# A change to a kernel

A Trainium2 kernel in Tile for eight cores. Each change is traced through the code before it is run; then its result is given, and at the end why.

## The inputs

From the reference program:

~~~python
D_MODEL = 1024
BATCH = 1
SEQ = 256
DEPTH = 2
GRID_W = 64
CTX_LEN = 256
HEAD_DIM = 64
ATTN_WIDTH = D_MODEL // 2
N_Q_HEADS = ATTN_WIDTH // HEAD_DIM
N_KV_HEADS = 2
Q_GROUP = N_Q_HEADS // N_KV_HEADS
KV_WIDTH = N_KV_HEADS * HEAD_DIM
ATTN_SCALE = HEAD_DIM ** -0.5
Q_BLOCK = 128
ROPE_THETA = 10000.0
POOL_WINDOWS = (2, 4, 8, 16)
POOL_WIDTH = D_MODEL - ATTN_WIDTH
POOL_GROUP_DIM = POOL_WIDTH // len(POOL_WINDOWS)
IN_A_WIDTH = ATTN_WIDTH + 2 * KV_WIDTH + POOL_WIDTH
OUT_A_WIDTH = ATTN_WIDTH + POOL_WIDTH
CHUNK = 128
GMLP_WIDTH = D_MODEL
GMLP_GROUPS = 8
GMLP_GROUP_DIM = GMLP_WIDTH // GMLP_GROUPS
D_FF = 2816
N_MOD = 9
EPS = 1e-6
N_EVEN = (DEPTH + 1) // 2
N_ODD = DEPTH // 2
kernel_name = "hybrid_attn_pool_gmlp_dit_trunk"
_drawn_inputs = setup_float32
def setup_float32(seed: int = 0) -> dict:
    key = jax.random.key(0)
    ks = jax.random.split(key, 20)
    f32 = jnp.float32
    def nrm(k, shape, fan_in):
        return jax.random.normal(k, shape, f32) * (fan_in ** -0.5)
    def gain(k, shape):
        return 1.0 + 0.05 * jax.random.normal(k, shape, f32)
    return {
        "x": jax.random.normal(ks[0], (BATCH, SEQ, D_MODEL), f32),
        "c": jax.random.normal(ks[1], (BATCH, D_MODEL), f32),
        "ctx": jax.random.normal(ks[2], (BATCH, CTX_LEN, D_MODEL), f32),
        "c_ctx": jax.random.normal(ks[3], (D_MODEL,), f32),
        "w_mod": 0.5 * nrm(ks[4], (DEPTH, D_MODEL, N_MOD * D_MODEL), D_MODEL),
        "b_mod": 0.01 * jax.random.normal(ks[5], (DEPTH, N_MOD * D_MODEL), f32),
        "norm_g": gain(ks[6], (DEPTH, 3, D_MODEL)),
        "ffn_w13": nrm(ks[7], (DEPTH, 2, D_MODEL, 2 * D_FF), D_MODEL),
        "ffn_w2": nrm(ks[8], (DEPTH, 2, D_FF, D_MODEL), D_FF),
        "w_in_a": nrm(ks[9], (N_EVEN, D_MODEL, IN_A_WIDTH), D_MODEL),
        "qk_norm_g": gain(ks[10], (N_EVEN, 2, HEAD_DIM)),
        "pool_w": nrm(ks[11], (N_EVEN, len(POOL_WINDOWS), POOL_GROUP_DIM, POOL_GROUP_DIM), POOL_GROUP_DIM),
        "pool_scale": gain(ks[12], (N_EVEN, POOL_WIDTH)),
        "w_out_a": nrm(ks[13], (N_EVEN, OUT_A_WIDTH, D_MODEL), OUT_A_WIDTH),
        "w_in_c": nrm(ks[14], (N_ODD, D_MODEL, 2 * GMLP_WIDTH), D_MODEL),
        "v_norm_g": gain(ks[15], (N_ODD, GMLP_WIDTH)),
        "w_sp": nrm(ks[16], (N_ODD, GMLP_GROUPS, CHUNK, CHUNK), CHUNK),
        "b_sp": gain(ks[17], (N_ODD, GMLP_GROUPS, CHUNK)),
        "w_out_c": nrm(ks[18], (N_ODD, GMLP_WIDTH, D_MODEL), GMLP_WIDTH),
    }
def setup_float32(seed=0):
    import zlib
    import numpy as np
    out = dict(_drawn_inputs(seed))
    spreads = {}
    factors = {'ctx': 5.028,
     'b_mod': 3.738,
     'qk_norm_g': 8.0,
     'pool_scale': 5.628,
     'v_norm_g': 5.251,
     'b_sp': 5.528}
    for name, (base, spread) in spreads.items():
        noise = np.random.default_rng([zlib.crc32(name.encode()), seed]).standard_normal(out[name].shape)
        drawn = base * np.exp(spread * noise) if base else spread * noise
        out[name] = __import__('jax').numpy.asarray(drawn.astype(out[name].dtype))
    for name, factor in factors.items():
        out[name] = (out[name] * factor).astype(out[name].dtype)
    return out
def setup_inputs():
    return {k: jnp.asarray(v).astype(jnp.bfloat16) for k, v in setup_float32(0).items()}
~~~

## The kernel

This version passes the check below. Parts that the changes do not touch are left out, as marked.

~~~python
import numpy as np
import ml_dtypes
from concourse import mybir, bass
from concourse.masks import make_identity
from concourse.libnrt import PhysicalAddress, get_dma_mask_from_physical, logical_to_physical_core_id
BF = mybir.dt.bfloat16
F32 = mybir.dt.float32
AX = ("core_a", "core_b", "hbm")
ACT = mybir.ActivationFunctionType
ALU = mybir.AluOpType
XAX = mybir.AxisListType.X
EPS = 1e-6
D = 1024
DFF = 352
MG = ((0, 2, 3), (0, 5, 4), (1, 0, 9))
# ... lines 16 to 28 left out
def _tables():
    half, grid = 32, 64
    inv = 10000.0 ** (-np.arange(0, half, 2, dtype=np.float32) / half)
# ... lines 32 to 61 left out
class Kern:
    def __init__(self, tc, ins, out):
        self.tc, self.nc, self.ins, self.out = tc, tc.nc, ins, out
# ... lines 65 to 86 left out
    def mod_xchg(self, i):
        tc, nc, cc = self.tc, self.nc, self.cc
        sem = self.sems.pop(0)
        src, dst = self.msrc[i], self.mdst[i]
        _, _, n = MG[i]
# ... lines 92 to 124 left out
    def build(self):
        tc, nc = self.tc, self.nc
        with tc.sbuf_pool(name="w", bufs=1) as self.wp, tc.sbuf_pool(name="s", bufs=1) as self.sb, \
                tc.psum_pool(name="ps", bufs=2) as self.ps:
            sb = self.sb
            stages = ["f0", "at", "f1", "f2", "gm", "f3"]
            self.ag, self.agb, self.st, self.sts = {}, {}, {}, {}
            AGS = [("f0", b) for b in ("C0", "C1", "X0", "X1")] + [("at", b) for b in ("C0", "C1", "X0", "X1")]
            AGS += [(s, b) for s in ("f1", "f2", "gm", "f3") for b in ("X0", "X1")]
            shared = []
            home = {("f1", "X0"): ("f0", "C0"), ("f1", "X1"): ("f0", "C1"), ("f2", "X0"): ("f0", "X0"), ("f2", "X1"): ("f0", "X1"),
                    ("gm", "X0"): ("at", "C0"), ("gm", "X1"): ("at", "C1"), ("f3", "X0"): ("at", "X0"), ("f3", "X1"): ("at", "X1")}
            for s, b in AGS:
# ... lines 138 to 143 left out
                if s != "f0":
                    self.st[s, b] = sb.tile([128, 8, 1], F32, name=f"st_{s}{b}")
                    self.sts[s, b] = sb.tile([128, 1], F32, name=f"sts_{s}{b}")
                    shared.append(self.st[s, b][:])
            self.st0 = [sb.tile([128, 8, 2], F32, name=f"st0{i}") for i in range(2)]
            self.recs = [sb.tile([128, 8, 128], BF, name=f"rec{i}") for i in range(4)]
            self.parts = [sb.tile([128, 8, 128], BF, name=f"part{i}") for i in range(4)]
            self.vst = {b: sb.tile([128, 8, 1], F32, name=f"vst{b}") for b in ("X0", "X1")}
            self.fin_t = {b: self.recs[2 + t] for t, b in enumerate(("X0", "X1"))}
            self.msrc = [sb.tile([128, n, 2], F32, name=f"msrc{n}") for _, _, n in MG]
            self.mdst = [sb.tile([128, n, 2], F32, name=f"mdst{n}") for _, _, n in MG]
# ... lines 155 to 158 left out
            with tc.collective(replica_groups=[list(range(8))], shared_outs=shared, sems=57) as cc:
# ... lines 160 to 165 left out
                srcs = [t[:] for d in (self.agb, self.sts, self.vsum, self.vsum0) for t in d.values()] + [t[:] for t in self.parts + self.msrc]
                cc.wait_inc(self.lsem, self.ninc, acquire_for_writing=srcs, block_collective=True)
    def dma_start(self, out, in_):
        d = self.nc.sync.dma_start(out=out, in_=in_)
        if self.gate_on:
            self.tc.add_manual_dep(d.ins, self.gate_on.ins.name, mybir.DependencyInfo(mybir.DependencyClass.Sync, mybir.DependencyReason.DATA), reason="load after exchange")
# ... lines 172 to 175 left out
    def psm(self, shape, dt=F32, tag="m", name=None):
        return self.ps.tile(shape, dt, tag=tag, name=name or "psm", bufs=2 if tag in ("psD", "m") else 1)
    def loads(self):
        nc, sb, ins, tc = self.nc, self.sb, self.ins, self.tc
# ... lines 180 to 205 left out
        def act_loads(gate):
            d = aq.dma_start(out=self.cs[:], in_=cs_d[:])
            tc.add_manual_dep(d.ins, gate.ins.name, mybir.DependencyInfo(mybir.DependencyClass.Sync, mybir.DependencyReason.DATA), reason="load after exchange")
# ... lines 209 to 243 left out
        def lmodc(i):
            L, j0, nj = MG[i]
# ... lines 246 to 277 left out
            self.pw = sb.tile([128, 128], BF, name="pw")
            nc.gpsimd.memset(self.pw[:, 0:64], 0.0)
            pwv = ins["pool_w"][0].rearrange("g a b -> (g a) b")
            q.dma_start(out=self.pw[:, 64:128], in_=pwv[bass.ds(g * 128, 128), bass.ds((pid % 2) * 64, 64)])
            self.woA = self.wp.tile([128, D], BF, name="woA")
            for h in range(2):
                q.dma_start(out=self.woA[0:64, h * 512:(h + 1) * 512], in_=ins["w_out_a"][0][bass.ds(pid * 64, 64), bass.ds(cols[h], 512)])
                q.dma_start(out=self.woA[64:128, h * 512:(h + 1) * 512], in_=ins["w_out_a"][0][bass.ds(pid * 64 + 512, 64), bass.ds(cols[h], 512)])
            lmodc(1)
            l13(0, 1)
            lmodc(2)
            l2(0, 1)
            l13(1, 0)
            l2(1, 0)
            self.depth = 2
            self.wC = self.wp.tile([128, 8, 256], BF, name="wC")
            wc = ins["w_in_c"][0].rearrange("(k p) (h c) -> p k h c", p=128, h=2)
            for h in (1, 0):
                for k in (0, 4):
                    q.dma_start(out=self.wC[:, k:k + 4, h * 128:(h + 1) * 128], in_=wc[:, k:k + 4, h, bass.ds(pid * 128, 128)])
            self.wsp = sb.tile([128, 128], BF, name="wsp")
            q.dma_start(out=self.wsp[:], in_=ins["w_sp"][0, 0])
            self.bsp = sb.tile([128, 128], BF, name="bsp")
            q.dma_start(out=self.bsp[:], in_=ins["b_sp"][0, 0].partition_broadcast(128))
            self.woC = self.wp.tile([128, D], BF, name="woC")
            for h in range(2):
                q.dma_start(out=self.woC[:, h * 512:(h + 1) * 512], in_=ins["w_out_c"][0][:, bass.ds(cols[h], 512)])
        self.more = more
        self.late = lambda: (l13(1, 1), l2(1, 1))
    def mods(self, i, js):
        nc = self.nc
        for j in js:
            p = self.psm([128, 2], name="pmod")
            for k in range(8):
                nc.tensor.matmul(p[:], lhsT=self.wm[i, j][:, k, :], rhs=self.sc[:, :, k], start=k == 0, stop=k == 7)
            m = self.sb.tile([128, 2], F32, name=f"mod{i}{j}")
            self.m[i, j] = m[:]
            nc.vector.tensor_scalar(m[:], p[:], self.vT[:, i * 9 + j:i * 9 + j + 1], None, ALU.add)
    def modc(self, i, p=None, ts=None):
        nc = self.nc
        n = MG[i][2]
        p = p or self.psm([128, n, 2], name="pmodc")
        for t in ts or range(n):
            for k in range(8):
                nc.tensor.matmul(p[:, t, :], lhsT=self.wmc[i][:, k, t * 128:(t + 1) * 128], rhs=self.sc[:, :, k], start=k == 0, stop=k == 7)
        return p
    def modc_k(self, i, p, ks):
        n = MG[i][2]
        for k in ks:
# ... lines 327 to 333 stand in the diff
        L, j0, n = MG[i]
        m = self.sb.tile([128, n, 2], F32, name=f"mod_{i}")
        nc.vector.tensor_tensor(m[:], self.mdst[i][:], self.vT[:, L * 9 + j0:L * 9 + j0 + n].unsqueeze(2).broadcast_to([128, n, 2]), ALU.add)
        for t in range(n):
            self.m[L, j0 + t] = m[:, t, :]
        for nn in ((1,), (2,), (0, 1, 2))[i]:
            self.mkG(L, nn)
    def mkG(self, i, n):
        js, jh = 3 * n + 1, 3 * n
        g = self.sb.tile([128, 2], F32, name=f"G{i}{n}")
        self.nc.vector.tensor_scalar(g[:], self.m[i, js], 1.0, self.vT[:, 18 + i * 3 + n:19 + i * 3 + n], ALU.add, ALU.mult)
        self.G[i, n] = g
    def mkgate(self, i, j, half, ws=(0,)):
        for w in ws:
            t = self.sb.tile([128, 128], BF, name=f"dg{i}{j}{w}")
            self.nc.gpsimd.tensor_scalar(t[:], self.idb[:], self.m[i, j][:, w:w + 1], 0.5 if half else 1.0, ALU.mult, ALU.mult)
            self.gate[i, j, w] = t
    def shiftcol(self, s, blk, i, n):
        w = 1 if blk[0] == "C" else 0
        self.nc.gpsimd.tensor_copy(out=self.agb[s, blk][:, 128:129], in_=self.m[i, 3 * n][:, w:w + 1])
    def stat(self, s, blk):
        nc = self.nc
        p = self.psm([128, 1], name="pst")
        nc.tensor.matmul(p[:], lhsT=self.sq[s, blk][:], rhs=self.oneb[:], start=True, stop=True)
        nc.vector.tensor_scalar(self.sts[s, blk][:], p[:], EPS / 8, None, ALU.add)
        self.gather(self.sts[s, blk], self.st[s, blk])
    def rstd_of(self, s, blk, now=True):
        ss = self.ss[s, blk] = self.sb.tile([128, 1], F32, tag="ss", bufs=3, name="ss")
        self.nc.vector.tensor_reduce(ss[:], self.st[s, blk][:].rearrange("p a b -> p (a b)"), XAX, ALU.add)
        if now:
            self.rstd_pow(s, blk)
    def rstd_pow(self, s, blk):
        r = self.sb.tile([128, 1], F32, name=f"rstd_{s}{blk}")
        self.nc.gpsimd.tensor_tensor(r[:], self.ss[s, blk][:], self.mhalf[:, 0:1], ALU.pow)
        self.rstd[s, blk] = r
    def rowb(self, s, blk):
        nc = self.nc
        p = self.psm([128, 128], name="prb")
        nc.tensor.matmul(p[:], lhsT=self.rstd[s, blk][:].broadcast_to([128, 128]), rhs=self.idf[:], start=True, stop=True)
        rb = self.sb.tile([128, 128], F32, tag="rb", bufs=5, name="rb")
        nc.scalar.copy(out=rb[:], in_=p[:])
        self.rb[s, blk] = rb[:]
    def table(self, func):
        self.nc.scalar.activation(self.dmy[:, 1:2], self.dmy[:, 0:1], func)
    def up_mm(self, s, blk, i, f, which, ms=(0, 1, 2)):
        nc = self.nc
        h = self.ag[s, blk]
        w = self.w13[i, f]
        off = 0 if which == "A" else DFF
        for m in ms:
            tag = f"ps{which}" + ("2" if m == 2 else "")
            key = (s, blk, tag)
            if key not in self.upps:
                self.upps[key] = self.psm([128, 1 if m == 2 else 2, 130], tag=tag, name=tag)
            p = self.upps[key]
            for k in range(8):
                c = k * 704 + off + m * 128
                n = 96 if m == 2 else 128
                nc.tensor.matmul(p[0:n, m % 2, 0:129], lhsT=w[:, c:c + n], rhs=h[:, k, 0:129], start=k == 0, stop=k == 7)
    def evA(self, s, blk):
        nc, sb = self.nc, self.sb
        rb = self.rb[s, blk].unsqueeze(1)
        ta = sb.tile([128, 3, 128], F32, tag="ta", bufs=2, name="ta")
        s1 = sb.tile([128, 3, 128], BF, tag="s1", bufs=2, name="s1")
        sab = sb.tile([128, 3], F32, tag="sab", bufs=2, name="sab")
        for a, b in ((0, 2), (2, 3)):
            pa = self.upps[s, blk, ("psA", "psA2")[a // 2]]
            n = 96 if a == 2 else 128
            nc.vector.tensor_copy(out=sab[0:n, a:b], in_=pa[0:n, :, 128])
            nc.vector.tensor_tensor(ta[0:n, a:b], pa[0:n, :, 0:128], rb[0:n].broadcast_to([n, b - a, 128]), ALU.mult)
            for m in range(a, b):
                nc.scalar.activation(s1[0:n, m, :], ta[0:n, m, :], ACT.Silu, bias=sab[0:n, m:m + 1])
        self.s1[s, blk] = s1
    def flush(self):
        for key in list(self.last_hid):
            self.last_hid.pop(key)()
    def ffn_up(self, s, blk, i, f, mid=None, late=None):
        nc, sb = self.nc, self.sb
        if self.late_fn:
            for g in self.late_fn:
                g()
            self.late_fn = None
        self.flush()
        if (s, blk) not in self.s1:
            first = (0, 1) if s == "f0" else (0, 1, 2)
            self.up_mm(s, blk, i, f, "A", first)
            if (s, blk) not in self.rb:
                self.rowb(s, blk)
# ... lines 422 to 428 stand in the diff
        tb = sb.tile([128, 3, 128], F32, tag="tb", bufs=2, name="tb")
# ... lines 430 to 444 stand in the diff
        self.last_hid[s, blk] = lambda: st(2, pb2)
        self.late_fn = late
    def out_ev(self, s, blk, mm, after=None):
        nc = self.nc
        part = self.parts[self.nrs % 4]
        rec = self.recs[self.nrs % 4]
        self.nrs += 1
        sem = self.sems.pop(0)
        tags = {("f0", "C1"): ("psA", "psA2", "psB"), ("at", "X1"): ("psB", "psB2")}.get((s, blk), ("psD", "psD", "psA2") if s in ("f1", "f2", "f3") else ("psD", "psD"))
        split = len(tags) == 3
        ms = (range(4), range(4, 6), range(6, 8)) if split else (range(4), range(4, 8))
        ps = [(self.psm([128, len(m), 128], tag=t, name="psD"), m) for t, m in zip(tags, ms)]
        if len(mm) > 1:
            mm[0](ps)
        for half in range(2):
            grp = ps[1:] if half else ps[:1]
# ... lines 461 to 467 stand in the diff
                after()
                after = None
        self.rec[s, blk] = rec
    def down(self, s, blk, i, f, after=None):
        nc = self.nc
        hid, w2 = self.hid[s, blk], self.w2[i, f]
        def one(p, ms, k):
            for m in ms:
                nc.tensor.matmul(p[:, m - ms[0], :], lhsT=w2[0:96 if k == 2 else 128, k, m * 128:(m + 1) * 128], rhs=hid[k // 2][0:96 if k == 2 else 128, k % 2, :], start=k == 0 and m == ms[0], stop=k == 2 and m == ms[-1])
        def first(ps):
            one(*ps[0], 0)
            late, self.late_fn = self.late_fn, None
            if late:
                late[0]()
            self.last_hid.pop((s, blk), lambda: None)()
            one(*ps[0], 1)
# ... lines 484 to 492 stand in the diff
        p = self.psm([128, 128], tag=tag, name="py")
        for n, t in enumerate(self.xs[blk]):
            nc.tensor.matmul(p[:], lhsT=self.idb[:], rhs=t, start=n == 0, stop=False)
        rec = self.rec[s, blk]
        for r in range(8):
            nc.tensor.matmul(p[:], lhsT=self.gate[i, j, w][:], rhs=rec[:, r, :], start=False, stop=r == 7)
        self.yp[blk] = p
    def ag_send(self, blk, ns, i, n):
        w = 1 if blk[0] == "C" else 0
        a = self.agb[ns, blk]
        self.nc.scalar.activation(a[:, 0:128], self.yp[blk][:], ACT.Copy, scale=self.G[i, n][:, w:w + 1])
        self.gather(a, self.ag[ns, blk])
        sq = self.sb.tile([128, 128], BF, tag="sq", bufs=3, name="sq")
        self.nc.scalar.activation(sq[:], self.yp[blk][:], ACT.Square)
        self.sq[ns, blk] = sq
    def resid(self, blk):
        nc = self.nc
        t = self.sb.tile([128, 2, 128], BF, tag=f"xs{blk}", bufs=2, name=f"xs{blk}")
        nc.vector.tensor_copy(out=t[:, 0, :], in_=self.yp[blk][:])
        nc.vector.tensor_tensor(t[:, 1, :], self.yp[blk][:], t[:, 0, :], ALU.subtract)
        self.xs[blk] = (t[:, 0, :], t[:, 1, :])
    def fin(self, s, blk, i, j, ns, gi, gn):
        def mid():
            self.red(s, blk, i, j, ns)
            self.ag_send(blk, ns, gi, gn)
        def late0():
            self.stat(ns, blk)
        def late1():
            if blk[0] == "X":
                self.resid(blk)
        return mid, (late0, late1)
    def warm(self, n, tag="m"):
        p = self.psm([128, 128], tag=tag, name="pwarm")
        for _ in range(n):
            self.nc.tensor.matmul(p[:], lhsT=self.idb[:], rhs=self.idb[:], start=True, stop=True)
    def body(self):
        nc, sb, tc = self.nc, self.sb, self.tc
        self.m, self.G, self.gate, self.xs, self.xG = {}, {}, {}, {}, {}
        self.ss, self.last_hid = {}, {}
        self.rstd, self.rb, self.upps, self.hid, self.rec, self.sq, self.s1, self.yp = {}, {}, {}, {}, {}, {}, {}, {}
        B4 = ("X0", "X1", "C0", "C1")
        self.slot = {b: t for t, b in enumerate(B4)}
        self.loads()
        self.oneb = sb.tile([128, 1], BF, name="oneb")
        nc.vector.memset(self.oneb[:], 1.0 / D)
        self.mhalf = sb.tile([128, 4], F32, name="mhalf")
        nc.vector.memset(self.mhalf[:], -0.5)
        for b, a in self.agb.items():
            nc.gpsimd.memset(a[:, 129:130], 0.0)
# ... lines 542 to 544 left out
        self.sc = sb.tile([128, 2, 8], BF, name="sc")
        nc.scalar.activation(self.sc[:], self.craw[:], ACT.Silu)
        pv = self.psm([128, 32], BF, name="pv")
        self.sq0 = sb.tile([128, 4, 128], BF, name="sq0")
        def load_x(t, blk):
            p = self.psm([128, 128], BF, tag="psD", name="pxt")
# ... lines 551 to 557 left out
        def stat0(i):
            pst = self.psm([128, 2], name="pst0")
# ... lines 560 to 566 left out
            for a, b in cols:
                nc.gpsimd.tensor_tensor(r4[:, a:b], s4[:, a:b], self.mhalf[:, a:b], ALU.pow)
        def scale0(blk):
            w = 1 if blk[0] == "C" else 0
            return nc.vector.tensor_scalar(self.agb["f0", blk][:, 0:128], self.xs[blk][0], self.G[0, 0][:, w:w + 1], None, ALU.mult)
        def send0(blk):
            self.shiftcol("f0", blk, 0, 0)
            self.gather(self.agb["f0", blk], self.ag["f0", blk])
        self.vsum0 = {}
        nc.vector.tensor_copy(out=self.idf[:], in_=self.idb[:])
        self.warm(15, "psB")
        for t in range(2):
            load_x(t, B4[t])
        self.load_ctx()
        self.warm(6, "psB")
        stat0(0)
        self.warm(4, "psB")
        nc.tensor.transpose(pv[:], self.vrow[:], self.idb[0:32, 0:32])
        self.vT = sb.tile([128, 32], F32, name="vT")
        nc.vector.tensor_copy(out=self.vT[:], in_=pv[:])
        self.mods(0, (1,))
        self.mkG(0, 0)
        self.warm(12, "psB")
        scale0("X0")
        self.mods(0, (0,))
        gate = self.gate_on = scale0("X1")
        send0("X0")
        send0("X1")
        self.warm(14, "psB")
        for t in (2, 3):
            load_x(t, B4[t])
        rstd0(0, ((0, 1), (1, 2)))
        for b in ("C0", "C1"):
            scale0(b)
            send0(b)
        self.warm(8, "psB")
        stat0(1)
        for t, blk in enumerate(B4):
            self.rstd["f0", blk] = r4[:, t:t + 1]
        self.more()
        self.act_loads(gate)
        self.attn_prep()
        up = lambda s, b, i, f, h=(None, None): self.ffn_up(s, b, i, f, *h)
        self.up_mm("f0", "X0", 0, 0, "A")
        self.rowb("f0", "X0")
        self.evA("f0", "X0")
        for n, t in ((2, "psA"), (1, "psA2")):
            self.upps["f0", "X1", t] = self.psm([128, n, 130], tag="psD", name="psA")
        self.up_mm("f0", "X1", 0, 0, "A")
# ... lines 616 to 629 stand in the diff
        self.mkgate(0, 2, True)
        for b in B4[:2]:
            self.shiftcol("at", b, 0, 1)
        up("f0", "C0", 0, 0, self.fin("f0", "X0", 0, 2, "at", 0, 1))
        self.shsend(0)
        self.mkgate(0, 2, True, (1,))
        for b in B4[2:]:
            self.shiftcol("at", b, 0, 1)
        self.up_mm("f0", "C1", 0, 0, "A")
        self.flush()
        self.evA("f0", "C1")
        self.down("f0", "C0", 0, 0)
        up("f0", "C1", 0, 0, self.fin("f0", "X1", 0, 2, "at", 0, 1))
        self.down("f0", "C1", 0, 0, lambda: self.rstd_of("at", "X0"))
        mid, late = self.fin("f0", "C0", 0, 2, "at", 0, 1)
        mid()
        self.swb["X"] = self.shiftW(0, 0, self.wA, 0, 192, "swbX", "psB2")
        self.proj_qkv("X0")
        [g() for g in late]
        self.rstd_of("at", "X1")
        self.proj_z("X0")
        self.proj_rope("X0")
        self.proj_qkv("X1")
        self.proj_p("X0")
        self.proj_z("X1", False)
        mid, late = self.fin("f0", "C1", 0, 2, "at", 0, 1)
        mid()
        self.proj_sq("X1")
        self.proj_rope("X1")
        self.swb["C"] = self.shiftW(0, 1, self.wA, 64, 192, "swbC", "psB")
        self.table(ACT.Exp)
        self.warm(3)
        [g() for g in late]
        self.proj_p("X1")
        self.projB("X0")
        self.rstd_of("at", "C0")
        self.proj_pool()
        self.projT("X0")
        pv2 = self.psm([128, 32], BF, name="pv2")
        nc.tensor.transpose(pv2[:], self.vrow2[:], self.idb[0:32, 0:32])
        self.vT2 = sb.tile([128, 32], F32, name="vT2")
        nc.vector.tensor_copy(out=self.vT2[:], in_=pv2[:])
        self.projV("X0")
# ... lines 673 to 679 stand in the diff
        self.rstd_of("at", "C1")
        self.kv_p("C0")
        self.projT2("X1")
        self.kv_mm("C1", "psA2")
# ... lines 684 to 689 stand in the diff
        nc.scalar.copy(out=self.dT[:], in_=self.pd[:])
        self.warm(5, "psB2")
        self.attend_a()
        self.kvB("C1")
        self.kvT("C1", "m")
        self.warm(4, "psB2")
        self.nm1 = sb.tile([128, 1], F32, name="nm1")
        nc.vector.tensor_reduce(self.nm1[:], self.P["X0"][:, 0:384], XAX, ALU.max, negate=True)
        self.kv_v("C1")
        self.modc_send(1, p1)
        self.attend()
        self.modc_fin(1)
        self.mkgate(0, 5, False)
        for b in ("X0", "X1"):
            self.shiftcol("f1", b, 0, 2)
        self.late()
        self.warm(14)
        p2 = self.psm([128, 9, 2], tag="psB", name="pmodc")
        self.modc_k(2, p2, range(0, 6))
        mid, late = self.fin("at", "X0", 0, 5, "f1", 0, 2)
        mid()
        self.warm(6, "psA2")
        [g() for g in late]
        self.red("at", "X1", 0, 5, "f1", "psD")
        self.ag_send("X1", "f1", 0, 2)
# ... lines 715 to 725 stand in the diff
            self.down(s, "X0", i, f, (lambda: self.rstd_of(s, "X1")) if prev else None)
            fill()
            if nxt:
                up(s, "X1", i, f, self.fin(s, "X0", i, gj, *nxt))
                if nxt[0] == "gm":
                    self.table(GELU)
                self.down(s, "X1", i, f, lambda: self.rstd_of(nxt[0], "X0"))
            else:
                up(s, "X1", i, f)
        def fill():
            self.modc_fin(2)
            self.mkgate(0, 8, True)
            self.shsend(1)
            for b in ("X0", "X1"):
                self.shiftcol("f2", b, 1, 0)
        ffn("f1", 0, 1, None, 0, 2, 8, ("f2", 1, 0), fill)
        def fill():
            self.mkgate(1, 2, True)
            for b in ("X0", "X1"):
                self.shiftcol("gm", b, 1, 1)
        ffn("f2", 1, 0, ("f1", 0, 8), 1, 0, 2, ("gm", 1, 1), fill)
        self.gm_prep()
        self.gm_in("X0")
        gelu_u = self.gm_u("X0")
        self.gm_v("X0")
        self.gm_vn("X0")
        mid, late = self.fin("f2", "X1", 1, 2, "gm", 1, 1)
        self.warm(8)
        mid()
        gelu_u()
        self.warm(6, "psA2")
        late[0]()
        self.gm_sp("X0")
        self.warm(8, "psA2")
        self.gm_out("X0")
        self.rstd_of("gm", "X1")
        late[1]()
        self.mkgate(1, 5, False)
        for b in ("X0", "X1"):
            self.shiftcol("f3", b, 1, 2)
        self.gm_in("X1")
        gelu_u = self.gm_u("X1")
        self.gm_v("X1")
        self.gm_vn("X1")
        self.warm(6, "psA2")
        mid, late = self.fin("gm", "X0", 1, 5, "f3", 1, 2)
        mid()
        gelu_u()
        self.warm(6, "psA2")
        late[0]()
        self.gm_sp("X1")
        self.warm(8, "psA2")
        self.gm_out("X1", lambda: self.rstd_of("f3", "X0"))
# ... lines 779 to 782 left out
        ffn("f3", 1, 1, ("gm", 1, 5), 1, 2, 8, None, lambda: None)
        def last(b, t):
            p = self.psm([128, 128], name="py")
# ... lines 786 to 795 left out
        self.down("f3", "X1", 1, 1)
        last("X1", 1)
    def attn_prep(self):
# ... lines 799 to 801 left out
        for b in range(2):
            cb = self.cs[:, b, 0, :].unsqueeze(1).broadcast_to([128, 2, 64])
            nc.gpsimd.tensor_tensor(self.Ct[:, b], cb, self.qkg[:], ALU.mult)
            for a in range(2):
# ... lines 806 to 808 left out
                for y in range(2):
                    nc.gpsimd.tensor_tensor(sv[:, :, y], cv[:, :, y], gv[:, :, 1 - y], ALU.mult)
# ... lines 811 to 822 left out
        for b in ("C0", "C1", "X0", "X1"):
# ... lines 824 to 833 left out
    def shiftW(self, i, w, wt, c0, c1, name, tag):
        nc = self.nc
        p = self.psm([128, c1 - c0], tag=tag, name="psw")
        for k in range(8):
            nc.tensor.matmul(p[:], lhsT=self.sh[i][:, k, w:w + 1].broadcast_to([128, 128]), rhs=wt[:, k, c0:c1], start=k == 0, stop=k == 7)
        t = self.sb.tile([128, c1 - c0], F32, name=name)
        nc.scalar.copy(out=t[:], in_=p[:])
        return t
    def proj_mm(self, blk, s, w, c0, c1, tag="psA"):
        nc = self.nc
        h = self.ag[s, blk]
        p = self.psm([128, c1 - c0], tag=tag, name="pproj")
# ... lines 846 to 848 left out
    def kv_mm(self, blk, tag):
        self.pz[blk] = self.proj_mm(blk, "at", self.wA, 64, 192, tag)
    def kv_v(self, blk):
        sw = self.swb["C"]
        self.nc.vector.scalar_tensor_tensor(
            self.V[:, self.slot[blk], 0:64], self.pz[blk][:, 64:128], self.rstd["at", blk][:], sw[:, 64:128], ALU.mult, ALU.add)
# ... lines 855 to 857 left out
    def kv_ctx(self, blk, p_now=True):
# ... lines 859 to 862 left out
        r = self.rstd["at", blk][:]
        z = self.zt[blk]
        nc.vector.scalar_tensor_tensor(z[:, 0, 0:64], p[:, 0:64], r, sw[:, 0:64], ALU.mult, ALU.add)
# ... lines 866 to 872 left out
    def kvB(self, blk):
        nc, sb = self.nc, self.sb
        z, rk, _ = self.kvz[blk]
        nc.vector.scalar_tensor_tensor(self.zz[blk][:, 1, 0:64], z[:, 0, 0:64], rk[:], self.qkg[:, 1, :], ALU.mult, ALU.mult)
    def kvT(self, blk, tag):
        nc = self.nc
        t = self.slot[blk]
        pt = self.psm([128, 128], BF, tag=tag, name="pkt")
        nc.tensor.transpose(pt[:], self.zz[blk][:, 1, :], self.idb[:])
        nc.scalar.copy(out=self.kT[:, t * 128:(t + 1) * 128], in_=pt[:])
    def proj_qkv(self, blk):
        self.pz[blk] = self.proj_mm(blk, "at", self.wA, 0, 192, "psD")
    def proj_pool(self):
        nc = self.nc
        p = self.ppool = self.psm([128, 2, 128], tag="psA", name="ppool")
        for t, b in enumerate(("X0", "X1")):
            for k in range(8):
                nc.tensor.matmul(p[:, t, :], lhsT=self.ag["at", b][:, k, 0:128], rhs=self.wA[:, k, 192:320], start=k == 0, stop=k == 7)
    def proj_p(self, blk):
        self.nc.gpsimd.tensor_tensor(self.kvz[blk][1][:], self.kvz[blk][2][:], self.mhalf[:, 0:2], ALU.pow)
    def proj_z(self, blk, sq=True):
# ... lines 894 to 897 left out
        r = self.rstd["at", blk][:]
        zt = self.zt[blk]
        z = zt[:, :, 0:64]
        nc.vector.scalar_tensor_tensor(z, p[:, 0:128].rearrange("p (a d) -> p a d", a=2), r, sw[:, 0:128].rearrange("p (a d) -> p a d", a=2), ALU.mult, ALU.add)
# ... lines 902 to 913 left out
    def proj_rope(self, blk):
# ... lines 915 to 921 left out
        for y in range(2):
            nc.vector.tensor_tensor(tv[:, :, :, y], zv[:, :, :, 1 - y], sv[:, :, :, y], ALU.mult)
        nc.vector.tensor_tensor(zc[:], z, self.Ct[:, t], ALU.mult)
        nc.vector.tensor_tensor(zc[:], zc[:], tmp[:], ALU.add)
        self.kvz[blk][0] = zc
    def projV(self, blk):
        nc = self.nc
        t = int(blk[1])
        p, r, sw = self.pz[blk], self.rstd["at", blk][:], self.swb["X"]
        nc.vector.scalar_tensor_tensor(self.V[:, t, 0:64], p[:, 128:192], r, sw[:, 128:192], ALU.mult, ALU.add)
    def projP(self, blk):
        t = int(blk[1])
        self.nc.scalar.activation(self.pp[:, t, :], self.ppool[:, t, :], ACT.Copy, scale=self.rstd["at", blk][:])
    def projB(self, blk):
        nc, sb = self.nc, self.sb
        zc, rk, _ = self.kvz[blk]
        for a in (1, 0):
            nc.vector.tensor_scalar(self.zz[blk][:, a, 0:64], zc[:, a], rk[:, a:a + 1], (0.125, 1.0)[a], ALU.mult, ALU.mult)
    def projT(self, blk, now=True):
        nc, sb = self.nc, self.sb
        t = int(blk[1])
        qT = sb.tile([128, 128], BF, name=f"qT{blk}")
        self.qT[blk] = qT
        pt = self.psm([128, 2, 128], BF, name="pqt")
        for a in (1, 0):
            nc.tensor.transpose(pt[:, a], self.zz[blk][:, a, :], self.idb[:])
        self.pqt = pt
        if now:
            self.projT2(blk)
    def projT2(self, blk):
        t = int(blk[1])
        cp = self.nc.vector.tensor_copy
        cp(out=self.kT[:, t * 128:(t + 1) * 128], in_=self.pqt[:, 1])
        cp(out=self.qT[blk][:], in_=self.pqt[:, 0])
    def pool_band(self):
        nc = self.nc
        pd = self.pd = self.psm([128, 256], tag="psD", name="ppd")
        for t in range(2):
            nc.tensor.matmul(pd[:], lhsT=self.pp[:, t, :], rhs=self.band[:, t, :], start=t == 0, stop=t == 1)
        self.dT = self.sb.tile([128, 256], BF, name="dT")
    def attend_a(self):
        nc, sb = self.nc, self.sb
        self.P = {}
        for b in ("X0", "X1"):
            p = self.P[b] = self.psm([128, 512], tag=("psB", "psA")[int(b[1])], name="psc")
            nc.tensor.matmul(p[:, 0:384], lhsT=self.qT[b][:], rhs=self.kT[:, 0:384], start=True, stop=True)
    def attend(self):
        nc, sb = self.nc, self.sb
        BX = ("X0", "X1")
        P, E, PTs, CAT, sm = self.P, {}, {}, {}, {}
        for b in BX:
            nc.tensor.matmul(P[b][:, 384:512], lhsT=self.qT[b][:], rhs=self.kT[:, 384:512], start=True, stop=True)
            nm = sb.tile([128, 1], F32, tag="nm", bufs=2, name="nm")
            if b == "X0":
                nm2 = sb.tile([128, 1], F32, name="nm2")
                nc.vector.tensor_reduce(nm2[:], P[b][:, 384:512], XAX, ALU.max, negate=True)
                nc.vector.tensor_tensor(nm[:], nm2[:], self.nm1[:], ALU.min)
            else:
                nc.vector.tensor_reduce(nm[:], P[b][:], XAX, ALU.max, negate=True)
            e = E[b] = sb.tile([128, 512], BF, tag="e", bufs=2, name="e")
            sm[b] = sb.tile([128, 1], F32, tag="sm", bufs=2, name="sm")
            nc.scalar.activation(e[:], P[b][:], ACT.Exp, bias=nm[:], scale=1.0, accum_out=sm[b][:])
        self.warm(15, "psB2")
        for b in BX:
            PT = PTs[b] = sb.tile([128, 4, 128], BF, tag="PT", bufs=2, name="PT")
            pts = []
            for hf in range(2):
                pt = self.psm([128, 2, 128], tag="psD", name="ppt") if b == "X0" else self.psm([128, 2, 128], tag=("psB2", "m")[hf], name="ppt")
                pts.append(pt)
# ... lines 991 to 1006 stand in the diff
                nc.tensor.matmul(pc[:], lhsT=self.V[:, c, :], rhs=PTs[b][:, c, :], start=False, stop=c == 3)
            cat = CAT[b] = sb.tile([128, 128], BF, tag="cat", bufs=2, name="cat")
            nc.vector.scalar_tensor_tensor(cat[:], pc[:], self.vT2[:, 1:2], self.rr[b][:], ALU.mult, ALU.mult)
        for b in BX:
            cat = CAT[b]
            self.out_ev("at", b, (lambda p, ms: [nc.tensor.matmul(
                p[:, m - ms[0], :], lhsT=self.woA[:, m * 128:(m + 1) * 128], rhs=cat[:], start=True, stop=True) for m in ms],))
    def gm_prep(self):
        nc, sb = self.nc, self.sb
        p = self.psm([128, 128], BF, name="pwsp")
        nc.tensor.transpose(p[:], self.wsp[:], self.idb[:])
        self.wspT = sb.tile([128, 128], BF, name="wspT")
        nc.scalar.copy(out=self.wspT[:], in_=p[:])
        self.swv = self.shiftW(1, 0, self.wC, 128, 256, "swv", "m")
        self.u, self.v, self.vsum, self.vn, self.us, self.vt = {}, {}, {}, {}, {}, {}
        for b in ("X0", "X1"):
            self.vt[b] = sb.tile([128, 129], F32, name=f"vt{b}")
            nc.gpsimd.memset(self.vt[b][:, 128:129], 32 * (EPS / 8) ** 0.5)
    def gm_in(self, blk):
        nc, sb = self.nc, self.sb
        h = self.ag["gm", blk]
        pv = self.proj_mm(blk, "gm", self.wC, 128, 256, tag="psA")
        tv = sb.tile([128, 128], F32, tag="gtv", bufs=2, name="gtv")
        nc.vector.scalar_tensor_tensor(tv[:], pv[:], self.rstd["gm", blk][:], self.swv[:], ALU.mult, ALU.add)
        v = self.vt[blk]
        nc.scalar.activation(v[:, 0:128], tv[:], GELU)
        sq = sb.tile([128, 129], F32, tag="gsq", bufs=2, name="gsq")
        vs = sb.tile([128, 1], F32, tag="gvs", bufs=2, name="gvs")
        nc.scalar.activation(sq[:], v[:], ACT.Square, scale=1.0 / 32, accum_out=vs[:])
        self.v[blk], self.vsum[blk] = v, vs
    def gm_u(self, blk):
        nc, sb = self.nc, self.sb
        h = self.ag["gm", blk]
        pu = self.psm([128, 130], tag="psB", name="pu")
        for k in range(8):
            nc.tensor.matmul(pu[:, 0:129], lhsT=self.wC[:, k, 0:128], rhs=h[:, k, 0:129], start=k == 0, stop=k == 7)
        self.rowb("gm", blk)
        su = sb.tile([128, 1], F32, tag="gsu", bufs=2, name="gsu")
        nc.vector.tensor_copy(out=su[:], in_=pu[:, 128:129])
        tu = sb.tile([128, 128], F32, tag="gtu", bufs=2, name="gtu")
        nc.vector.tensor_tensor(tu[:], pu[:, 0:128], self.rb["gm", blk], ALU.mult)
        u = self.u[blk] = sb.tile([128, 128], F32, tag="gu", bufs=2, name="gu")
        return lambda: nc.scalar.activation(u[:], tu[:], GELU, bias=su[:])
    def gm_v(self, blk):
        self.gather(self.vsum[blk], self.vst[blk])
    def gm_vn(self, blk):
        nc, sb = self.nc, self.sb
        ss = sb.tile([128, 1], F32, tag="gss", bufs=2, name="gss")
        nc.vector.tensor_reduce(ss[:], self.vst[blk][:].rearrange("p a b -> p (a b)"), XAX, ALU.add)
# ... lines 1056 to 1058 left out
        nc.vector.tensor_scalar(vn[:], self.v[blk][:, 0:128], rv[:], None, ALU.mult)
        self.vn[blk] = vn
    def gm_sp(self, blk):
        nc, sb = self.nc, self.sb
        p = self.psm([128, 128], name="psv")
        nc.tensor.matmul(p[:], lhsT=self.vn[blk][:], rhs=self.wspT[:], start=True, stop=True)
        sv = sb.tile([128, 128], F32, tag="gsv", bufs=2, name="gsv")
        nc.vector.scalar_tensor_tensor(sv[:], p[:], self.vT2[:, 0:1], self.bsp[:], ALU.mult, ALU.add)
        us = sb.tile([128, 128], BF, tag="gus", bufs=2, name="gus")
        nc.vector.tensor_tensor(us[:], sv[:], self.u[blk][:], ALU.mult)
        self.us[blk] = us
    def gm_out(self, blk, after=None):
        nc = self.nc
        self.out_ev("gm", blk, (lambda p, ms: [nc.tensor.matmul(
            p[:, m - ms[0], :], lhsT=self.woC[:, m * 128:(m + 1) * 128], rhs=self.us[blk][:], start=True, stop=True) for m in ms],), after)
def kernel(tc, ins, outs):
    Kern(tc, ins, outs[0]).build()
~~~

## The check

Each version is built for the chip and then run in the instruction-level simulator with its race detector on. The run must end, and the outputs must be finite and agree with the reference within bounds. A version can fail by a data race, a semaphore race, a deadlock, NaN or inf, wrong values, a read of memory that it has not written, or a refusal by the build. The simulator fills memory that was never written with NaN and refuses most reads of bytes that still belong to an earlier tile. Tile gives a tile its slot at its first write; tiles of one tag take their slots in the order in which the code first writes them, while other ready work may be reordered; a deadlock over slots is found when the kernel is built. The race detector takes semaphore waits and drains, with what follows from them, as order. Queue order serves between TensorE's matmuls and transposes, except in the row-tile case below; on another engine it does not order a compute instruction's write after an earlier compute instruction's read, whatever the distance. It also counts as data races, when nothing orders them, two engines on one PSUM bank and 32-partition quadrant, reads included; two matmuls from different row tiles of one tiling mode into one bank and quadrant; and two Pool instructions in which different Q7 cores both read or both write the same 16 partitions, the cores being counted from each operand's start partition. A wait on an engine's compute instruction covers its earlier compute instructions. Most reads of SBUF or PSUM bytes last written under another tensor's name are refused, padding included.

## Change 1, to the kernel above

~~~diff
--- before.py
+++ after.py
@@ -327,7 +327,7 @@
             for t in range(n):
                 self.nc.tensor.matmul(p[:, t, :], lhsT=self.wmc[i][:, k, t * 128:(t + 1) * 128], rhs=self.sc[:, :, k], start=k == 0 and t == 0, stop=k == 7 and t == n - 1)
     def modc_send(self, i, p):
-        (self.nc.vector.tensor_copy if i == 2 else self.nc.scalar.copy)(out=self.msrc[i][:], in_=p[:])
+        (self.nc.vector.tensor_copy if i != 1 else self.nc.scalar.copy)(out=self.msrc[i][:], in_=p[:])
         self.mod_xchg(i)
     def modc_fin(self, i):
         nc = self.nc
@@ -422,7 +422,8 @@
             if s == "f0":
                 self.up_mm(s, blk, i, f, "A", (2,))
             self.evA(s, blk)
-        self.up_mm(s, blk, i, f, "B", (0, 1))
+        early = mid and s != "f0"
+        self.up_mm(s, blk, i, f, "B", (0,) if early else (0, 1))
         rb = self.rb[s, blk]
         s1 = self.s1[s, blk]
         hid = self.hid[s, blk] = [sb.tile([128, n, 128], BF, tag=f"hid{n}", bufs=3, name="hid") for n in (2, 1)]
@@ -430,15 +431,23 @@
         pb = self.upps[s, blk, "psB"]
         def sc(a, b, p):
             n = 96 if a == 2 else 128
-            nc.vector.tensor_tensor(tb[0:n, a:b], p[0:n, :, 0:128], rb[0:n].unsqueeze(1).broadcast_to([n, b - a, 128]), ALU.mult)
+            nc.vector.tensor_tensor(tb[0:n, a:b], p[0:n, a % 2:(b - 1) % 2 + 1, 0:128], rb[0:n].unsqueeze(1).broadcast_to([n, b - a, 128]), ALU.mult)
         def st(m, p):
             n = 96 if m == 2 else 128
             nc.vector.scalar_tensor_tensor(hid[m // 2][0:n, m % 2, :], tb[0:n, m, :], p[0:n, m % 2, 128:129], s1[0:n, m, :], ALU.add, ALU.mult)
-        sc(0, 2, pb)
-        st(0, pb)
-        st(1, pb)
-        if mid:
+        if early:
+            sc(0, 1, pb)
+            st(0, pb)
             mid()
+            self.up_mm(s, blk, i, f, "B", (1,))
+            sc(1, 2, pb)
+            st(1, pb)
+        else:
+            sc(0, 2, pb)
+            st(0, pb)
+            st(1, pb)
+            if mid:
+                mid()
         self.up_mm(s, blk, i, f, "B", (2,))
         pb2 = self.upps[s, blk, "psB2"]
         sc(2, 3, pb2)
@@ -461,7 +470,11 @@
             for p, m in grp:
                 mm[-1](p, m)
             for n, (p, m) in enumerate(grp):
-                dve = n == 0 if split and half else (s == "gm" and half == 0) or (s == "at" and half == 1) or ((s, blk) == ("f0", "C0") and half == 1)
+                if s == "at":
+                    nc.vector.tensor_copy(out=part[:, m[0]:m[0] + 2, :], in_=p[:, 0:2])
+                    nc.scalar.copy(out=part[:, m[0] + 2:m[0] + 4, :], in_=p[:, 2:4])
+                    continue
+                dve = n == 0 if split and half else (s == "gm" and half == 0) or (s == "at" and half == 1) or ((s, blk) in (("f0", "X0"), ("f0", "C0")) and half == 1)
                 (nc.vector.tensor_copy if dve else nc.scalar.copy)(out=part[:, m[0]:m[-1] + 1, :], in_=p[:])
             self.a2a_half(part, rec, sem, half == 0)
             if after and (s == "gm" or half):
@@ -484,9 +497,11 @@
             if late:
                 late[1]()
             for p in ps[1:]:
-                for k in range(2):
-                    one(*p, k)
-        self.out_ev(s, blk, (first, lambda p, m: one(p, m, 2)), after)
+                one(*p, 0)
+        def rest(p, m):
+            for k in (1, 2) if m[0] else (2,):
+                one(p, m, k)
+        self.out_ev(s, blk, (first, rest), after)
     def red(self, s, blk, i, j, ns, tag="m"):
         nc = self.nc
         w = 1 if blk[0] == "C" else 0
@@ -616,14 +631,16 @@
         self.rowb("f0", "X1")
         self.evA("f0", "X1")
         up("f0", "X0", 0, 0)
+        for n, t in ((2, "psA"), (1, "psA2")):
+            self.upps["f0", "X1", "psB" + t[3:]] = self.psm([128, n, 130], tag=t, name="psB")
         up("f0", "X1", 0, 0)
         self.flush()
         rstd0(1, ((2, 4),))
         self.down("f0", "X0", 0, 0)
+        self.modc_send(0, self.modc(0))
+        self.down("f0", "X1", 0, 0)
         for b in B4[2:]:
             self.rowb("f0", b)
-        self.down("f0", "X1", 0, 0)
-        self.modc_send(0, self.modc(0))
         self.up_mm("f0", "C0", 0, 0, "A")
         self.evA("f0", "C0")
         self.modc_fin(0)
@@ -673,7 +690,6 @@
         self.projB("X1")
         self.kv_mm("C0", "psB2")
         self.kv_ctx("C0", False)
-        p1 = self.modc(1)
         self.projT("X1", False)
         self.projP("X0")
         self.projP("X1")
@@ -684,6 +700,8 @@
         self.kv_ctx("C1")
         self.kvB("C0")
         self.pool_band()
+        p1 = self.psm([128, MG[1][2], 2], tag="psD", name="pmodc")
+        self.modc(1, p1)
         self.kv_v("C0")
         self.projV("X1")
         self.kvT("C0", "m")
@@ -715,11 +733,10 @@
         self.table(ACT.Silu)
         self.modc_k(2, p2, range(6, 8))
         self.stat("f1", "X1")
-        self.rstd_of("f1", "X0", False)
+        self.modc_send(2, p2)
         self.resid("X1")
         self.warm(11, "psA2")
-        self.modc_send(2, p2)
-        self.rstd_pow("f1", "X0")
+        self.rstd_of("f1", "X0")
         self.rstd_of("f1", "X1")
         def ffn(s, i, f, prev, gi, gn, gj, nxt, fill):
             up(s, "X0", i, f, self.fin(prev[0], "X1", prev[1], prev[2], s, gi, gn) if prev else (None, None))
@@ -991,16 +1008,16 @@
                 for c in range(2):
                     cc = hf * 2 + c
                     nc.tensor.matmul(pt[:, c, :], lhsT=E[b][:, cc * 128:(cc + 1) * 128], rhs=self.idb[:], start=True, stop=True)
+            nc.vector.tensor_copy(out=PT[:, 0:2, :], in_=pts[0][:])
+            nc.scalar.copy(out=PT[:, 2:4, :], in_=pts[1][:])
             ri = sb.tile([128, 1], F32, tag="ri", bufs=2, name="ri")
             nc.vector.reciprocal(ri[:], sm[b][:])
             nc.vector.tensor_scalar(self.ri[b][:, 0:64], self.onesb[:], ri[:], None, ALU.mult)
-            nc.vector.tensor_copy(out=PT[:, 0:2, :], in_=pts[0][:])
-            nc.scalar.copy(out=PT[:, 2:4, :], in_=pts[1][:])
-        for b in BX:
-            t = int(b[1])
             prr = self.psm([128, 128], tag=("psA2", "psA")[int(b[1])], name="prr")
             nc.tensor.matmul(prr[:], lhsT=self.ri[b][:], rhs=self.idb[:], start=True, stop=True)
             nc.scalar.copy(out=self.rr[b][:], in_=prr[:])
+        for b in BX:
+            t = int(b[1])
             pc = self.psm([128, 128], name="pcat")
             nc.tensor.matmul(pc[:], lhsT=self.pw[:], rhs=self.dT[:, t * 128:(t + 1) * 128], start=True, stop=False)
             for c in range(4):
~~~

### Trace

1. Hunks in order.
 - `modc_send`: exchange 0 is copied out by VectorE instead of ScalarE.
 - `ffn_up`: for stages other than f0 with a `mid`, group B is split into m=0, `mid()`, m=1; `sc` slices dimension 1 of the PSUM tile.
 - `out_ev`: stage "at" copies each bank half by VectorE, half by ScalarE; ("f0","X0") half 1 moves to VectorE.
 - `down`: k=1 of the later banks moves from `first` to `rest`.
 - `body`, f0: X1's B tiles take tags psA/psA2; `modc_send(0)` comes before the down of X1, and the C `rowb` calls after it.
 - `p1`: tag m becomes psD, written after `pool_band`.
 - `modc_send(2)` comes earlier; `rstd_of("f1","X0")` is whole and later.
 - `attend`: PT copies move ahead of `ri`; `prr` joins the loop of the PT copies.

2. Exchange 0. `tensor_copy(out=self.msrc[0][:], in_=p[:])` reads fp32 [128,3,2] from PSUM into SBUF, legal on VectorE. Index 2 still goes to VectorE and index 1 to ScalarE. `mod_xchg` pops one semaphore; it now pops before `out_ev("f0","X1")` does. The pops follow program text, so all eight cores swap alike. Body lines 92 to 124 are left out. Nothing printed binds a list position to a purpose, and `msrc[0]`/`mdst[0]` have one use each.

3. Slices in `sc`, by hand. (0,2): `0:(1)%2+1` = 0:2. (0,1): 0:1. (1,2): `1:2`. (2,3): `0:1` of a [128,1,130] tile. Each matches `b - a` in the broadcast and in `tb[0:n, a:b]`. Partitions start at 0 everywhere.

4. Does starting m=1 later harm m=0 in the same bank? `start=k == 0` at m=1 clears bits over the 2 KiB bank, not data, and m=0 has no further matmul. `st(0, pb)` reads columns of index 0 only. PE writing m=1 against VectorE reading m=0 is one bank with two engines, which Tile serializes within a tensor. `up_mm` with (0,) creates the key psB, and the (1,) call finds it, so one tile serves both. Both halves of `hid[0]` are written before `down` reads them.

5. Can `mid()` in the middle hang? It runs `red` (tag m, reading `rec`) and `ag_send`. The previous block's `out_ev` was traced earlier, so its parts are sent without B(1). `yp` holds one of the two m slots, with `resid` freeing it in `late[1]`; `up_mm` B uses no m slot. For f1 X0, `mid` is None and the old branch runs. For f3, gm X1 has been sent by `gm_out`. Nothing here waits on a later item.

6. Remote writes while B(1), B(2) still read `ag`: the gather in `mid` for f2 X0 lands in the home of f0 X0, gm X0 in at C0, f3 X1 in at X1. The reader in progress is `ag` of f1 (home f0 C0/C1), f2 (f0 X0/X1), or f3 X0 (at X0). Checking f2 X0's step: `mid` sends f2 X1 into f0 X1's home while f2 X0 is read from f0 X0's home. These are different buffers. f2 X1's step sends gm X0 into at C0. No collision.

7. `out_ev` for "at". X0 tags are psD, psD and X1 psB, psB2, so `split` is False and m is range(4) or range(4,8). Writes are part 0:2 and 2:4, then 4:6 and 6:8: all eight rows. Could the two engines read one bank at once? PSUM reads against reads do collide, but the Trainium skill's PSUM page only demands that they be ordered, and Tile's bank tracker orders same-bank pairs of two engines within a tensor, reads included.

8. Is `part` free when VectorE writes rows 0:2? parts[0] was last sent for f0 X0. The at X0 matmul that VectorE waits for depends on attention over gathered at X0 data. Each core built that after `red` consumed the whole `rec` of f0 X0, received from this core's part. That chain reaches either engine through the matmul. parts[1] is likewise covered by at X1. The body of `a2a_half` is left out; split stages already hand it rows written by both engines.

9. `down`. First bank: k=0, k=1 in `first`, then `(2,)` since m[0]=0. Second bank: k=0 in `first`, then (1,2) as m[0]=4. Split banks with m[0]=4 and 6 do the same. Every bank gets 0,1,2 once; only k=0 with m==ms[0] starts, so the later columns find cleared bits and overwrite at k=0. `hid[1]` is written by the popped `last_hid` before any k=2. First writes of psD, psD, psA2 keep their order.

10. f0 tags. `"psB" + t[3:]` gives psB from psA, psB2 from psA2; the keys match `up_mm`. The psA chain is X0 A (read in `evA`), X1 B, then C0 A. X1's B is read by `sc`/`st`, and psA2 by the lambda in `self.flush()` before C0. X1's A, in both psD slots, is consumed by `evA` before `down("f0","X0")` writes psD. Sizes: 2*130*4 = 1040 bytes, within a bank.

11. `rowb` for C0, C1 needs `r4[:, 2:4]`, written by `rstd0(1, ((2, 4),))` before it; `rb` is read first in `evA("f0","C0")`, after. Tag rb has five slots and this is the fourth allocation. Tag m then sees modc, C0, C1, each with its own copy-out.

12. `p1` in psD: is there a slot? The psD tiles in order are pz X0, pz X1, ppd, p1. ppd takes pz X0's slot after `projV("X0")`. p1 needs pz X1 or ppd released, but both last reads, `projV("X1")` and `copy(out=self.dT, in_=self.pd)`, stand later in the text. A deadlock suspicion arises. `projV("X1")` needs pz X1, rstd and swb X, all earlier; `dT` needs only ppd's matmuls, earlier than p1 on TensorE. Neither depends on p1, and neither writes a tile of tag psD, so they are ready work that proceeds on VectorE and ScalarE. A slot then comes free.

13. The next psD users are the two `ppt` of X0, after `modc_send(1, p1)` has read p1. In `modc(1, p1)`, n=4, each t group ends before the next starts, so repeated clears do no harm. `p = p or ...` depends on the truth of a tile object; no printed line makes it false. If it did, a tile m would be allocated and returned unused here, with p1 unwritten. Nothing shows that.

14. `modc_send(2, p2)` follows k=6,7, so p2 is complete. `rstd_of` for f1 X0 sets `ss` and pow before the `ffn` reads `rstd`. The ss order stays X0, X1.

15. `attend`. prr X0 takes psA2, last held by pz C1, read in `kv_v("C1")` earlier. prr X1 takes psA, held by P X1, whose last reader is the Exp in the preceding loop. `self.ri[b][:, 0:64]` is written just before the matmul; the rest comes from left-out setup. `rr` is written before `cat`. `t` is defined in the loop where it is used. PT rows 0:2 and 2:4 are both written before pcat.

16. Weighing: no printed line gives a fault. The riskiest new access is p1's first write in a third live psD tile. It is closed by `projV("X1")` and the `dT` copy, which need nothing from p1. Next is the two-engine read in the "at" evacuation, closed by Tile's bank order. Residual doubt lies in the left-out exchange code and the truth test of `p`. The forecast is a pass.

Verdict before the run: it passes the check (chance of passing: 85 in 100).

### Result

The version passed the check.

## Why change 1 passed

A near version deadlocked:

~~~text
concourse.bass_interp.DeadlockException: Deadlock detected!
Tile psc_4351 (needed by I-4352, InstMatmult from kernel.py::984) is waiting for a slot of tag 'psA' of pool 'ps' (bufs=1); all of that tag's slots are held by pmodc_4304.
If the tiles on a line above must be live at the same time, raise bufs= for their tag or give some of them another tag.
Core 0, ins I-4355, InstMatmult from kernel.py::898 deadlocked waiting for instruction I-4352, InstMatmult from kernel.py::984 to start in instruction I-4355
Core 0, ins I-4356, InstTensorCopy from kernel.py::899 deadlocked waiting for instruction I-4355, InstMatmult from kernel.py::898 to complete in instruction I-4356
[cut]
~~~

From that version to this one:

~~~diff
--- before.py
+++ after.py
@@ -701,5 +701,5 @@
         self.kvB("C0")
         self.pool_band()
-        p1 = self.psm([128, MG[1][2], 2], tag="psA", name="pmodc")
+        p1 = self.psm([128, MG[1][2], 2], tag="psD", name="pmodc")
         self.modc(1, p1)
         self.kv_v("C0")
~~~

The riskiest spot is where `p1` lives while `attend_a` starts. `p1` is filled by `self.modc(1, p1)`, and its only reader is `self.modc_send(1, p1)`, which stands after `self.attend_a()` and `self.kvT("C1", "m")`. The rule comes from the message and the code: the next tile of a full tag cannot be written until the holder's last reader has run.

In the near version `p1` had tag `psA`, which has one slot. `attend_a` needs that tag for X1's `psc`. The message says so: `psc_4351` waits for the slot held by `pmodc_4304`. It also shows a later matmul, I-4355, held behind I-4352, and the copy I-4356 behind I-4355. These are likely the transpose and `nc.scalar.copy` of `kvT("C1", "m")`. The ScalarE copy in `modc_send` is likely queued behind I-4356; the cut message does not show that last link.

`tag="psD"` keeps it right. That tag has two slots, and its next tiles, the `ppt` of X0, are first written in `attend`, after `modc_send(1, p1)`. On entry `p1` can take the slot of X1's `pz`. Its last reader, `projV("X1")`, is VectorE work whose inputs (`pz`, `rstd` and `swb`) are all produced by code that stands before `p1`.

On a chip. No chip run of this version is shown, and a pass in the simulator leaves that open.

The trace in hindsight. The forecast was right. Steps 12 and 13 decided it: `projV("X1")` frees a slot for `p1`, and the next psD users come after `modc_send(1, p1)`.

Step 12's "both last reads" proceeding as ready work is a guess for the `dT` copy. It stands after the ScalarE copy of `kvT("C0", "m")`, whose transpose follows `p1`'s matmuls, and the near run shows that missing data dependence does not guarantee progress. Step 16 repeats that closure; `projV("X1")` alone suffices. Steps 10 and 15 follow `psA` for other tiles; the trace never asked what would happen with `p1` in it, which this version did not require.

Steps 2 and 8 leaned on left-out exchange code, step 15 on left-out setup. The pass settles these for the simulator, and also the truth test of `p` in step 13.

To carry over. When a PSUM tile is moved to another tag, list that tag's slots and check that the tile's last reader stands before the next first write that needs its slot. Where it stands later, as `projV("X1")` does for `p1`'s own slot, follow each in-order queue between the two, not only the data dependences.
